# A change to a kernel

A Trainium2 kernel in Tile. Each change is traced through the code before it is run; then its result is given, and at the end why.

## The inputs

From the reference program:

~~~python
D_MODEL = 1024
BATCH = 1
SEQ = 128
DEPTH = 2
DEC_BATCH = 1
DEC_SEQ = 512
PAST_LEN = 128
GRID_W = 64
Q_BLOCK = 128
RMS_EPS = 1e-6
ROPE_THETA = 10000.0
MLA_HEADS = 8
MLA_NOPE = 64
MLA_ROPE = 32
MLA_V = 64
Q_LORA = 256
KV_LORA = 128
GQA_HEADS = 8
GQA_KV_HEADS = 2
GQA_HEAD_DIM = 64
POOL_WINDOWS = (2, 4, 8, 16)
POOL_GROUP = 128
POOL_WIDTH = POOL_GROUP * len(POOL_WINDOWS)
D_FF = 2816
N_BRANCH = 3
MLA_OUT = MLA_HEADS * MLA_V
GQA_OUT = GQA_HEADS * GQA_HEAD_DIM
IN_SPLITS = (Q_LORA, KV_LORA + MLA_ROPE, GQA_HEADS * GQA_HEAD_DIM, GQA_KV_HEADS * GQA_HEAD_DIM,
             GQA_KV_HEADS * GQA_HEAD_DIM, POOL_WIDTH, N_BRANCH * D_MODEL)
IN_COLS = Q_LORA + KV_LORA + MLA_ROPE + (GQA_HEADS + 2 * GQA_KV_HEADS) * GQA_HEAD_DIM + POOL_WIDTH + N_BRANCH * D_MODEL
kernel_name = "hybrid_diffusion_mla_gqa_pool_convffn_step"
~~~

The reference program's inputs, by name, type and shape:

~~~text
x_prompt: float32 [1, 128, 1024]
x_sample: float32 [1, 512, 1024]
c: float32 [1, 1024]
cache_mla_ckv: float32 [1, 2, 128, 128]
cache_mla_krope: float32 [1, 2, 128, 32]
cache_gqa_k: float32 [1, 2, 128, 2, 64]
cache_gqa_v: float32 [1, 2, 128, 2, 64]
c_ctx: float32 [1024]
w_ada: float32 [2, 1024, 6144]
b_ada: float32 [2, 6144]
g_norm_mix: float32 [2, 1024]
w_in: float32 [2, 1024, 4768]
g_q_a: float32 [2, 256]
w_q_b: float32 [2, 256, 768]
g_kv_a: float32 [2, 128]
w_kv_b: float32 [2, 128, 1024]
g_q_gqa: float32 [2, 64]
g_k_gqa: float32 [2, 64]
w_pool: float32 [2, 4, 128, 128]
pool_scale: float32 [2, 512]
w_br_a: float32 [2, 512, 1024]
w_br_b: float32 [2, 512, 1024]
w_br_c: float32 [2, 512, 1024]
w_out: float32 [2, 1024, 1024]
g_norm_ffn: float32 [2, 1024]
w_up: float32 [2, 1024, 5632]
conv_w: float32 [2, 3, 2816]
conv_b: float32 [2, 2816]
w_down: float32 [2, 2816, 1024]
g_final: float32 [1024]
~~~

## The kernel

This version passes the check below. Parts that the changes do not touch are left out, as marked.

~~~python
from contextlib import ExitStack
import numpy as np
import concourse.bass as bass
import concourse.tile as tile
from concourse import mybir
from concourse._compat import with_exitstack
F32 = mybir.dt.float32
F32R = mybir.dt.float32r
I32 = mybir.dt.int32
AF = mybir.ActivationFunctionType
ALU = mybir.AluOpType
AX = mybir.AxisListType
PSUM = bass.MemoryType.PSUM
DRAM = bass.MemoryType.DRAM
L = 2
D = 1024
KT = 8
P = 128
CTX = 128
LAT = 512
T = CTX + LAT
NK = T + 128
HT = T // 2
GRID_W = 64
EPS = 1e-6
THETA = 10000.0
# ... lines 27 to 33 stand in the diff
RSQRT_SEED = float(0x5F3759DF - 0x400000)
_INS = [
    "x_prompt", "x_sample", "c", "cache_mla_ckv", "cache_mla_krope", "cache_gqa_k", "cache_gqa_v",
    "c_ctx", "w_ada", "b_ada", "g_norm_mix", "w_in", "g_q_a", "w_q_b", "g_kv_a", "w_kv_b",
    "g_q_gqa", "g_k_gqa", "w_pool", "pool_scale", "w_br_a", "w_br_b", "w_br_c", "w_out",
    "g_norm_ffn", "w_up", "conv_w", "conv_b", "w_down", "g_final",
# ... lines 40 to 43 left out
def _rope_tables(dim):
    half = dim // 2
# ... lines 46 to 60 left out
def _constants():
# ... lines 62 to 80 left out
    out["k_selb"] = sb
    el = np.ones((P, 4, 8), f32)
    er = np.ones((P, 4, 8), f32)
    for g, w in enumerate(WINDOWS):
        for t in range(w // 2):
            el[:, g, t] = w / (t + w // 2)
        for i in range(w // 2 - 1):
            er[:, g, i] = w / (w - 1 - i)
# ... lines 89 to 94 stand in the diff
    def __iter__(self):
        return self
    def __next__(self):
        while self.gens:
            c = next(self.gens[0], None)
            if c is not None:
                return c
            self.gens.pop(0)
        raise StopIteration
class Kern:
    def __init__(self, tc, ins, outs, st):
        self.tc, self.nc, self.i, self.o = tc, tc.nc, ins, outs
        pool = lambda name, **k: st.enter_context(tc.tile_pool(name=name, bufs=1, **k))
        self.pc = pool("const")
        self.pw = pool("w")
        self.pg = pool("g")
# ... lines 111 to 116 stand in the diff
        self.n = 0
    def nm(self, s):
        self.n += 1
        return f"{s}_{self.n}"
    def phase(self, name):
        self.ph_name = name
        if self.ph is not None:
            self.ph.release()
            self.ph = None
        if name:
            self.ph = self.tc.alloc_tile_pool(name=self.nm(name), bufs=1, reuse_waits="tile")
    def psum(self, mode):
        if mode != self.psum_mode:
# ... lines 130 to 134 left out
            self.pp = self.tc.alloc_tile_pool(name=self.nm("ps" + mode), bufs=1, space=PSUM, reuse_waits="tile")
        self.dense_tag = "mm" if mode == "dense" else "d"
    def g(self, cols=T, dt=F32, name="g", x=False):
        n = NX.get(self.ph_name)
        if x and n:
            return self.ph.tile([P, PW], dt, tag="gx", bufs=n, name=self.nm(name))[:, :cols]
        return self.pg.tile([P, T], dt, tag="g", bufs=NG, name=self.nm(name))[:, :cols]
    def kt(self, cols=NK, dt=F32, name="k"):
        return self.ph.tile([P, NK], dt, tag="k", bufs=6 if self.ph_name == "A" else 5, name=self.nm(name))[:, :cols]
    def pt2(self, tag, bufs):
        return self.pp.tile([P, 2, 512], F32, tag=tag, bufs=bufs, name=self.nm(tag))
    def pt1(self, tag, bufs):
        return self.pp.tile([P, 512], F32, tag=tag, bufs=bufs, name=self.nm(tag))
    def mm(self):
        return self.pt2("mm", 3) if self.psum_mode == "dense" else self.pt2("s", 2)
    def sm(self):
# ... lines 151 to 162 stand in the diff
            for k in range(kt):
                nc.sync.dma_start(ws[:, k * n:k * n + n].rearrange("p (h d) -> p h d", h=h), src[:, k])
        nc.scalar.activation(wh[:, :sz], ws[:, :sz], AF.Copy)
        nc.vector.tensor_tensor(wl[:, :sz], ws[:, :sz], wh[:, :sz].bitcast(F32), ALU.subtract)
        return (wh[:, :sz].rearrange("p (k n) -> p k n", k=kt), wl[:, :sz].rearrange("p (k n) -> p k n", k=kt))
    def wsrc(self, name, l, r0, kt, c0, n):
        return self.i[name][l, r0:r0 + kt * P, c0:c0 + n].rearrange("(k p) n -> p k n", p=P)
    def win(self, l, c0, n=P):
        return self.weights(self.wsrc("w_in", l, 0, KT, c0, n), KT, n)
    def split(self, src, out=None):
        nc = self.nc
        hi, lo = out if out is not None else (self.g(dt=F32R, name="hi"), self.g(dt=F32R, name="lo"))
        nc.scalar.activation(hi, src, AF.Copy)
        nc.vector.tensor_tensor(lo, src, hi.bitcast(F32), ALU.subtract)
        return hi, lo
    def dense(self, w, acts, ev, m=P, wcol=0, tag=None):
        nc = self.nc
        wh, wl = w
        n = len(acts)
        tag = tag or self.dense_tag
        whole = tag != "d"
        for part in ((0, 1),) if whole else ((0,), (1,)):
            self.tiles += 1
            ps = self.mm() if whole else self.pt1("d", 1)
            for k, (ah, al) in enumerate(acts):
                a, b = wh[:, k, wcol:wcol + m], wl[:, k, wcol:wcol + m]
                for lhsT, r, first, last in ((a, ah, k == 0, False), (a, al, False, False), (b, ah, False, k == n - 1)):
                    for h in part:
                        dst = ps[:m, h, :HT] if whole else ps[:m, :HT]
                        nc.tensor.matmul(dst, lhsT, r[:, HT * h:HT * h + HT], start=first, stop=last)
                if k < n - 1:
                    yield 408 * len(part)
            if whole:
                ev(ps[:m, :, :HT], None)
            else:
# ... lines 198 to 203 stand in the diff
    @staticmethod
    def pieces(h):
        out = []
        for s, a, b, hh in ((0, 0, CTX, 0), (1, CTX, HT, 0), (1, HT, T, 1)):
            if h is None or h == hh:
# ... lines 209 to 238 stand in the diff
            self.nc.tensor.matmul(
                ps[:, h, :HT], self.selb[:, var, :], r[:, HT * h:HT * h + HT], start=True, stop=True)
        return ps[:, :, :HT]
# ... lines 242 to 300 stand in the diff
        self.g_fin = b[:, 30:38]
        self.conv_b = [b[:, 38 + 22 * l:60 + 22 * l] for l in range(L)]
        self.g_kg = [b[:, 84 + l:85 + l] for l in range(L)]
        self.conv_w = [cols[k].rearrange("p (t f) -> p t f", t=3) for k in "CD"]
        gs = ct("gs", [P, 6])
        nc.vector.tensor_scalar(gs[:, 0:4], b[:, 16:20], float(96 ** -0.5), None, ALU.mult)
# ... lines 307 to 337 stand in the diff
                    ps[32 * q:32 * q + 32, :256], self.csil[:, k, :], wv[:, :, q, :],
                    start=k == 0, stop=k == KT - 1, tile_position=(0, 32 * q),
                )
            yield 520
        tr = self.g(256, name="adat")
        nc.vector.transpose(tr, ps[:, :256])
        m = self.mod[l][:, 8 * v:8 * v + 8, :]
        nc.vector.tensor_tensor(
            m, tr.rearrange("p (t j) -> p t j", j=32)[:, :, 0:2],
            self.b_ada[l][:, 8 * v:8 * v + 8].unsqueeze(2).to_broadcast([P, 8, 2]), ALU.add,
        )
        if v in (1, 4):
            dst, gg = (self.sca[l], self.g_mix[l]) if v == 1 else (self.scf[l], self.g_ffn[l])
            nc.vector.scalar_tensor_tensor(
                dst, m, 1.0, gg.unsqueeze(2).to_broadcast([P, 8, 2]), ALU.add, ALU.mult
            )
        if v in (2, 5):
# ... lines 355 to 383 stand in the diff
                self.x[j][:, xs], ps[pi], gate[:, j, s:s + 1], self.x[j][:, xs], ALU.mult, ALU.add)
    def rope_tab(self, tab):
        out = []
        for k in ("cos", "sin"):
            t = self.g(LAT, name=k)
            self.nc.sync.dma_start(t, self.i[f"k_{k}{tab}"])
            out.append(t)
        self.tab = out
    def rope(self, a, swap, n=P):
        nc = self.nc
        cos, sin = self.tab
        lat = a[:n, CTX:T]
# ... lines 396 to 402 left out
        ps = self.sm()
# ... lines 404 to 411 left out
        ps = self.sm()
# ... lines 413 to 420 left out
    def ptiles(self):
        return (self.ph.tile([P, 5, 256], F32R, tag="pth", bufs=2, name=self.nm("pth")),
                self.ph.tile([P, 5, 256], F32R, tag="ptl", bufs=1, name=self.nm("ptl")))
# ... lines 424 to 433 left out
    def o_add(self, o, dst, row0):
# ... lines 435 to 438 left out
        rs = slice(row0, row0 + 64)
        nc.scalar.activation(tmp[rs], o[ob:ob + 64, :n], AF.Copy)
        nc.vector.tensor_tensor(dst[rs], o[rs, :n], tmp[rs], ALU.add)
    def attend(self, pairs, res):
# ... lines 443 to 448 left out
        def score(n):
# ... lines 450 to 453 left out
            sc, vl = got[j]
# ... lines 455 to 472 left out
        def trans(n):
            j, a, q = units[n]
            p = state[n]
            if a is None:
                hl = self.ptiles()
# ... lines 478 to 490 left out
        def value(n):
            j, a, q = units[n]
            sc, vl = got[j]
            if a is None:
                hl = state["pt%d" % n]
# ... lines 496 to 506 left out
            hl = state.pop("pt%d" % n)
# ... lines 508 to 530 left out
        for n, c0 in enumerate([C_GK] + [C_GQ + P * j for j in range(4)] + [C_GV]):
# ... lines 532 to 535 left out
    def gqa_prep(self, l, raw):
        nc, i = self.nc, self.i
        self.rope_tab("g")
        ps_n = self.sm()
        for n in range(5):
            sq = self.g(name="gsq", x=True)
# ... lines 542 to 555 left out
        for src, x0, x1 in ((pt[:, :T], 0, 10), (vc, 10, 12)):
# ... lines 557 to 593 left out
    def gqa_pair(self, j):
        nc = self.nc
        _, kd, v = self.gq
# ... lines 597 to 603 left out
        return [lambda ps, qsl, ksl, a=a: score(ps, qsl, ksl, a) for a in self.gqs[j]], [vl, vl]
        yield
    def mla_prep(self, l):
        nc, i = self.nc, self.i
# ... lines 608 to 622 stand in the diff
            self.win(l, C_KR, 32), self.h,
            lambda ps, h: nc.scalar.activation(self.half(kr[:32, :T], h), ps, AF.Copy), m=32)
        self.out_tr(kr[:32, 0:CTX], 32, self.o[3][0, l])
        self.rope(kr, 8, 32)
        self.in_tr(i["cache_mla_krope"][0, l], 32, kr[:32, T:NK])
        krh, krl = self.kt(dt=F32R, name="krh"), self.kt(dt=F32R, name="krl")
        self.split(kr[:32], out=(krh[:32], krl[:32]))
# ... lines 630 to 666 left out
    def mla_pair(self, l, j):
# ... lines 668 to 678 left out
        def evq(ps, h):
            for a in range(2):
                rows = nr[a]
# ... lines 682 to 684 left out
        yield from self.dense(wq, qn, evq, tag="s")
# ... lines 686 to 689 left out
        ps = self.mm()
# ... lines 691 to 696 left out
        for a in range(2):
            rows = nr[a]
# ... lines 699 to 726 left out
    def pool_mix(self, l, res):
        nc = self.nc
        late = None
        for gi, win in enumerate(WINDOWS):
# ... lines 731 to 733 left out
            def ev(ps, h):
                for s, xs, pi in self.pieces(h):
                    o = 8 if s == 0 else 16
                    nc.scalar.activation(u[:, xs.start + o:xs.stop + o], ps[pi], AF.Copy)
# ... lines 738 to 757 left out
            late = self.pool_out(l, gi, pl, res)
        yield from self.gate(l, 2, 0)
        yield from late
    def pool_out(self, l, gi, pl, res):
# ... lines 762 to 764 left out
        sc = self.pscale[l][:, gi:gi + 1]
# ... lines 766 to 771 left out
    def gate(self, l, bi, j):
        th = self.g(name="th", x=True)
        self.th[bi, j] = th
        yield from self.dense(
            self.win(l, C_GATE + D * bi + P * j), self.h,
            lambda ps, h: self.nc.scalar.activation(self.half(th, h), ps, AF.Tanh, scale=0.5))
    def branch(self, l, bi, wname, acts, m, first=False):
        nc = self.nc
        wb = None
        for j in range(KT):
            if (bi, j) not in self.th:
                yield from self.gate(l, bi, j)
            th = self.th.pop((bi, j))
            if j % 2 == 0:
                wb = self.weights(self.wsrc(wname, l, 0, 4, P * j, 256), 4, 256)
            if first:
                m.append(self.g(name="m"))
            dst = m[j] if first else th
            def ev(ps, h):
                nc.vector.scalar_tensor_tensor(self.half(dst, h), self.half(th, h), 1.0, ps, ALU.add, ALU.mult)
                if not first:
                    a = m[j] if h is None else self.half(m[j], h)
# ... lines 794 to 840 stand in the diff
        for j in range(KT):
            self.nc.sync.dma_start(self.xd[j], self.x[j])
        self.x = None
    def unspill(self):
# ... lines 845 to 864 stand in the diff
            pass
    def rest(self, side):
        while self.tiles:
            next(side)
        self.dense_tag = "s"
        self.all(side)
    @staticmethod
    def along(main, side, share):
        a = b = 0.0
        for c in main:
            a += c
            while b < share * a:
                d = next(side, None)
                if d is None:
                    share = 0.0
                    break
# ... lines 881 to 896 stand in the diff
            side = self.gqa_raw(l, raw)
            self.along(self.mla_prep(l), side, SHARE_P)
            while self.tiles:
                next(side)
            self.psum("att")
            self.along(self.attend([lambda j=j: self.mla_pair(l, j) for j in range(4)], ao), side, SHARE_A)
            self.rest(side)
            self.phase("B")
            self.psum("dense")
            side = Feed(self.gqa_prep(l, raw), ada)
            self.along(Feed(self.pool_mix(l, co), self.branch(l, 2, "w_br_c", co, m, first=True)), side, 0.25)
            while len(side.gens) > 1 or self.open:
                next(side)
            ah = [self.split(a) for a in ao]
            ao.clear()
            self.psum("att")
            side = self.branch(l, 0, "w_br_a", ah, m)
            self.along(self.attend([lambda j=j: self.gqa_pair(j) for j in range(4)], bo), side, SHARE_B)
# ... lines 915 to 941 stand in the diff
    Kern(tc, ins, outs, ctx).run()
def kernel(**inputs):
    import concourse.bacc as bacc
    from concourse.bass_utils import run_bass_kernel_spmd
# ... lines 946 to 949 left out
    for name, a in given.items():
        arrays[f"in_{name}"] = a
        ins[name] = nc.dram_tensor(f"in_{name}", a.shape, mybir.dt.from_np(a.dtype), kind="ExternalInput").ap()
    outs = [nc.dram_tensor(f"out_{n}", s, F32, kind="ExternalOutput").ap() for n, s in enumerate(_OUTS)]
# ... lines 954 to 957 left out
~~~

## The check

Each version is built for the chip and then run in the instruction-level simulator with its race detector on. The run must end, and the outputs must be finite and agree with the reference within bounds. A version can fail by a data race, a semaphore race, a deadlock, NaN or inf, wrong values, a read of memory that it has not written, or a refusal by the build. The simulator fills memory that was never written with NaN and refuses most reads of bytes that still belong to an earlier tile. Tile gives a tile its slot at its first write; tiles of one tag take their slots in the order in which the code first writes them, while other ready work may be reordered; a deadlock over slots is found when the kernel is built.

## Change 1, to the kernel above

~~~diff
--- before.py
+++ after.py
@@ -27,7 +27,7 @@
 HEADS = 8
 DFF = 2816
 NF = DFF // P
-CHUNKS = (8, 8, 6)
+CHUNKS = (9, 8, 5)
 WINDOWS = (2, 4, 8, 16)
 C_QA, C_CKV, C_KR, C_GQ, C_GK, C_GV, C_POOL, C_GATE = 0, 256, 384, 416, 928, 1056, 1184, 1696
 PW = 664
@@ -89,6 +89,16 @@
     out["k_edgel"] = el
     out["k_edger"] = er
     return out
+class WList:
+    def __init__(self, parts):
+        self.parts = [WPart(p) for p in parts]
+    def __iter__(self):
+        return iter(self.parts)
+class WPart:
+    def __init__(self, tiles):
+        self.tiles = tiles
+    def __getitem__(self, at):
+        return self.tiles[at[1]][:, at[2]]
 class Feed:
     def __init__(self, *gens):
         self.gens = list(gens)
@@ -111,6 +121,9 @@
         self.pd = pool("dr", space=DRAM)
         self.ph = self.pp = None
         self.psum_mode = None
+        self.hh, self.hl = [self.pg.tile([P, KT, T], F32R, name=t) for t in ("hh", "hl")]
+        self.h = [(self.hh[:, j], self.hl[:, j]) for j in range(KT)]
+        self.late = None
         self.th = {}
         self.tiles = 0
         self.ph_name = None
@@ -151,12 +164,11 @@
         return self.pt1("sm", 2) if self.psum_mode == "dense" else self.pt1("o", 1)
     def small(self, cols, tag, bufs=2):
         return self.pc.tile([P, cols], F32, tag=tag, bufs=bufs, name=self.nm(tag))
-    def weights(self, src, kt, n, h=None):
+    def weights(self, src, kt, n, h=None, out=None):
         nc = self.nc
         sz = kt * n
         ws = self.pw.tile([P, 1024], F32, tag="ws", bufs=NWS, name=self.nm("ws"))
-        wh = self.pw.tile([P, 1024], F32R, tag="wh", bufs=2, name=self.nm("wh"))
-        wl = self.pw.tile([P, 1024], F32R, tag="wl", bufs=2, name=self.nm("wl"))
+        wh, wl = out or [self.pw.tile([P, 1024], F32R, tag=t, bufs=2, name=self.nm(t)) for t in ("wh", "wl")]
         if h is None:
             nc.sync.dma_start(ws[:, :sz].rearrange("p (k n) -> p k n", k=kt), src)
         else:
@@ -198,6 +210,39 @@
                 ev(ps[:m, :HT], part[0])
             self.tiles -= 1
             yield 408 * len(part)
+    def dense_half(self, ps, w, acts, h, wcol=0, ev=None):
+        nc = self.nc
+        wh, wl = w
+        n = len(acts)
+        for k, (ah, al) in enumerate(acts):
+            a, b = wh[:, k, wcol:wcol + P], wl[:, k, wcol:wcol + P]
+            for lhsT, r, first, last in ((a, ah, k == 0, False), (a, al, False, False), (b, ah, False, k == n - 1)):
+                nc.tensor.matmul(ps, lhsT, r[:, HT * h:HT * h + HT], start=first, stop=last)
+            if k < n - 1:
+                yield 408
+        if ev:
+            ev(ps, h)
+        yield 408
+    def dense_first(self, jobs):
+        ps = [self.mm() for _ in jobs]
+        gens = []
+        for h in range(2):
+            gens = [self.dense_half(p[:, h, :HT], w, self.h, h, ev=ev) for p, (w, ev) in zip(ps, jobs)]
+            if h == 0:
+                for g in gens:
+                    yield from g
+                self.finish()
+        while gens:
+            for g in list(gens):
+                c = next(g, None)
+                if c is None:
+                    gens.remove(g)
+                else:
+                    yield c
+    def finish(self):
+        if self.late is not None:
+            self.all(self.late)
+            self.late = None
     @staticmethod
     def half(ap, h=None):
         return ap.rearrange("p (a b) -> p a b", a=2) if h is None else ap[:, HT * h:HT * h + HT]
@@ -209,30 +254,36 @@
                 sl = slice(a - HT * hh, b - HT * hh)
                 out.append((s, slice(a, b), (slice(None), hh, sl) if h is None else (slice(None), sl)))
         return out
-    def stat(self, ps, sq, var, first, last):
-        for q in range(4):
+    def stat(self, ps, sq, var, first, last, half=None):
+        c0 = 0 if half is None else 2 * half
+        for n in range(4 if half is None else 2):
+            q = c0 + n
             self.nc.tensor.matmul(
-                ps[32 * q:32 * q + 32, :160], self.seln[:, var, :], sq[:, 160 * q:160 * q + 160],
+                ps[32 * q:32 * q + 32, :160], self.seln[:, var, :], sq[:, 160 * n:160 * n + 160],
                 start=first, stop=last, tile_position=(0, 32 * q),
             )
-    def rsqrt(self, ps):
-        nc = self.nc
-        hv = self.small(160, "rs_v", 1)
-        r = self.small(160, "rs_r", 1)
-        t = self.small(160, "rs_t", 1)
-        nc.vector.tensor_scalar(hv, ps[:, :160], EPS, 0.5, ALU.add, ALU.mult)
-        nc.vector.tensor_scalar(r.bitcast(I32), hv.bitcast(I32), 1, None, ALU.logical_shift_right)
+    def rsqrt(self, ps, half=None):
+        nc = self.nc
+        rows = slice(0, P) if half is None else slice(64 * half, 64 * half + 64)
+        if half != 1:
+            self.rs = [self.small(160, n, 1) for n in ("rs_v", "rs_r", "rs_t")]
+        v, r, t = (a[rows] for a in self.rs)
+        nc.vector.tensor_scalar(v, ps[rows, :160], EPS, 0.5, ALU.add, ALU.mult)
+        to = []
+        for q in range(rows.start // 32, rows.stop // 32):
+            s = slice(32 * q - rows.start, 32 * q - rows.start + 32)
+            to.append((self.rdiag[32 * q:32 * q + 32, 160 * q:160 * q + 160], s))
+        self.newton(v, r, t, to)
+        return self.rdiag
+    def newton(self, v, r, t, to=None):
+        nc = self.nc
+        nc.vector.tensor_scalar(r.bitcast(I32), v.bitcast(I32), 1, None, ALU.logical_shift_right)
         nc.vector.tensor_scalar(r.bitcast(I32), r.bitcast(I32), -1.0, RSQRT_SEED, ALU.mult, ALU.add)
         for it in range(3):
             nc.vector.tensor_tensor(t, r, r, ALU.mult)
-            nc.vector.tensor_tensor(t, t, hv, ALU.mult)
-            if it < 2:
-                nc.vector.scalar_tensor_tensor(r, t, 1.5, r, ALU.subtract, ALU.mult, reverse0=True)
-        for q in range(4):
-            s = slice(32 * q, 32 * q + 32)
-            nc.vector.scalar_tensor_tensor(
-                self.rdiag[s, 160 * q:160 * q + 160], t[s], 1.5, r[s], ALU.subtract, ALU.mult, reverse0=True)
-        return self.rdiag
+            nc.vector.tensor_tensor(t, t, v, ALU.mult)
+            for dst, s in to if to and it == 2 else [(r, slice(None))]:
+                nc.vector.scalar_tensor_tensor(dst, t[s], 1.5, r[s], ALU.subtract, ALU.mult, reverse0=True)
     def bcast(self, r, var):
         ps = self.mm()
         for h in range(2):
@@ -242,59 +293,93 @@
     def setup(self):
         nc, i = self.nc, self.i
         ct = lambda name, shape: self.pc.tile(shape, F32, name=name)
+        vec = lambda ap: ap.rearrange("(k p) -> k p", p=P)
+        lvec = lambda ap: ap.rearrange("l (k p) -> (l k) p", p=P)
         self.ident = ct("ident", [P, P])
+        rows = {k: self.g(P, name="rows") for k in "EABCD"}
+        nc.sync.dma_start(rows["E"][0:8], vec(i["c"][0]))
+        nc.sync.dma_start(rows["E"][8:16], vec(i["c_ctx"]))
         nc.sync.dma_start(self.ident, i["k_ident"])
-        rows = {k: self.g(P, name="rows") for k in "ABCD"}
-        vec = lambda ap: ap.rearrange("(k p) -> k p", p=P)
-        nc.sync.dma_start(rows["A"][0:8], vec(i["c"][0]))
-        nc.sync.dma_start(rows["A"][8:16], vec(i["c_ctx"]))
-        nc.sync.dma_start(rows["A"][16:32], i["g_norm_mix"].rearrange("l (k p) -> (l k) p", p=P))
-        nc.sync.dma_start(rows["A"][32:128], i["b_ada"].rearrange("l (k p) -> (l k) p", p=P))
+        self.wa = {}
         xt = []
-        for t in range(5):
-            a = self.pw.tile([P, 1024], F32, tag="ws", bufs=NWS, name=self.nm("xt"))
-            nc.sync.dma_start(a, i["x_prompt"][0] if t == 0 else i["x_sample"][0, 128 * (t - 1):128 * t])
-            xt.append(a)
-            if t == 0:
-                self.seln = ct("seln", [P, 8, 32])
-                nc.sync.dma_start(self.seln, i["k_seln"])
-        b = rows["B"]
-        nc.sync.dma_start(b[0:16], i["g_norm_ffn"].rearrange("l (k p) -> (l k) p", p=P))
-        nc.sync.dma_start(b[16:20], i["g_q_a"].rearrange("l (k p) -> (l k) p", p=P))
-        nc.sync.dma_start(b[20:22], i["g_kv_a"])
-        nc.sync.dma_start(b[22:30], i["pool_scale"].rearrange("l (k p) -> (l k) p", p=P))
-        nc.sync.dma_start(b[30:38], vec(i["g_final"]))
-        nc.sync.dma_start(b[38:82], i["conv_b"].rearrange("l (k p) -> (l k) p", p=P))
+        for k in range(KT):
+            for v in (0, 1):
+                self.wa[v, k] = self.ada_w(0, v, k, self.ph, "wa", 11)
+            if k < 5:
+                a = self.ph.tile([P, D], F32, tag="xt", bufs=5, name=self.nm("xt"))
+                nc.sync.dma_start(a, i["x_prompt"][0] if k == 0 else i["x_sample"][0, P * (k - 1):P * k])
+                xt.append(a)
+        self.seln = ct("seln", [P, 8, 32])
+        nc.gpsimd.dma_start(self.seln, i["k_seln"])
+        a, b = rows["A"], rows["B"]
+        nc.gpsimd.dma_start(a[0:96], lvec(i["b_ada"]))
+        nc.gpsimd.dma_start(a[96:112], lvec(i["g_norm_mix"]))
+        self.selb = ct("selb", [P, 7, P])
+        nc.gpsimd.dma_start(self.selb, i["k_selb"])
+        nc.gpsimd.dma_start(b[0:16], lvec(i["g_norm_ffn"]))
+        nc.gpsimd.dma_start(b[16:20], lvec(i["g_q_a"]))
+        nc.gpsimd.dma_start(b[20:22], i["g_kv_a"])
+        nc.gpsimd.dma_start(b[22:30], lvec(i["pool_scale"]))
+        nc.gpsimd.dma_start(b[30:38], vec(i["g_final"]))
+        nc.gpsimd.dma_start(b[38:82], lvec(i["conv_b"]))
         for d in range(2):
-            nc.sync.dma_start(b[82:84, 64 * d:64 * d + 64], i["g_q_gqa"])
-            nc.sync.dma_start(b[84:86, 64 * d:64 * d + 64], i["g_k_gqa"])
+            nc.gpsimd.dma_start(b[82:84, 64 * d:64 * d + 64], i["g_q_gqa"])
+            nc.gpsimd.dma_start(b[84:86, 64 * d:64 * d + 64], i["g_k_gqa"])
         for l, k in ((0, "C"), (1, "D")):
-            nc.sync.dma_start(rows[k][0:66], i["conv_w"][l].rearrange("t (k p) -> (t k) p", p=P))
-        self.selb = ct("selb", [P, 7, P])
-        nc.sync.dma_start(self.selb, i["k_selb"])
+            nc.gpsimd.dma_start(rows[k][0:66], i["conv_w"][l].rearrange("t (k p) -> (t k) p", p=P))
         self.edgel = ct("edgel", [P, 4, 8])
-        nc.sync.dma_start(self.edgel, i["k_edgel"])
+        nc.gpsimd.dma_start(self.edgel, i["k_edgel"])
         self.edger = ct("edger", [P, 4, 8])
-        nc.sync.dma_start(self.edger, i["k_edger"])
+        nc.gpsimd.dma_start(self.edger, i["k_edger"])
+        self.rdiag = ct("rdiag", [P, T])
+        nc.gpsimd.memset(self.rdiag, 0.0)
         cols = {}
-        for k, n in (("A", 128), ("B", 86), ("C", 66), ("D", 66)):
-            ps = self.sm()
+        def columns(k, n):
+            ps = self.mm()[:, 0]
             nc.tensor.transpose(ps[:, :n], rows[k][0:n], self.ident[:n, :n])
             cols[k] = ct("cols" + k, [P, n])
             nc.vector.tensor_copy(cols[k], ps[:, :n])
-            if k == "A":
-                self.csil = ct("csil", [P, 8, 32])
-                nc.gpsimd.memset(self.csil, 0.0)
-                th = self.small(16, "cth", 1)
-                nc.scalar.activation(th, cols["A"][:, 0:16], AF.Tanh, scale=0.5)
-                nc.vector.scalar_tensor_tensor(th, th, 1.0, cols["A"][:, 0:16], ALU.add, ALU.mult)
-                nc.vector.tensor_scalar(self.csil[:, :, 1], th[:, 0:8], 0.5, None, ALU.mult)
-                nc.vector.tensor_scalar(self.csil[:, :, 0], th[:, 8:16], 0.5, None, ALU.mult)
+        columns("E", 16)
+        self.csil = ct("csil", [P, 8, 32])
+        nc.vector.memset(self.csil, 0.0)
+        th = self.small(16, "cth", 1)
+        nc.scalar.activation(th, cols["E"], AF.Tanh, scale=0.5)
+        nc.vector.scalar_tensor_tensor(th, th, 1.0, cols["E"], ALU.add, ALU.mult)
+        nc.vector.tensor_scalar(self.csil[:, :, 1], th[:, 0:8], 0.5, None, ALU.mult)
+        nc.vector.tensor_scalar(self.csil[:, :, 0], th[:, 8:16], 0.5, None, ALU.mult)
+        self.mod = [ct(f"mod{l}", [P, 48, 2]) for l in range(L)]
+        self.sca = [ct(f"sca{l}", [P, 8, 2]) for l in range(L)]
+        self.scf = [ct(f"scf{l}", [P, 8, 2]) for l in range(L)]
+        self.g1h = [ct(f"g1h{l}", [P, 8, 2]) for l in range(L)]
+        self.g2h = [ct(f"g2h{l}", [P, 8, 2]) for l in range(L)]
+        self.x = [self.g(name="x") for _ in range(KT)]
+        def tokens(t):
+            for q in range(2):
+                ps = self.mm()[:, 0]
+                for j in range(4):
+                    k = 4 * q + j
+                    nc.tensor.transpose(ps[:, P * j:P * j + P], xt[t][:, P * k:P * k + P], self.ident)
+                for j in range(4):
+                    dst = self.x[4 * q + j][:, P * t:P * t + P]
+                    if j % 2:
+                        nc.vector.tensor_copy(dst, ps[:, P * j:P * j + P])
+                    else:
+                        nc.scalar.activation(dst, ps[:, P * j:P * j + P], AF.Copy)
+            yield
+        ada = [self.ada(0, v) for v in (0, 1)]
+        for k in range(KT):
+            for a in ada:
+                next(a)
+            if k < 5:
+                self.all(tokens(k))
+            if k == 1:
+                columns("A", 112)
+            if k == 5:
+                for n, c in (("B", 86), ("C", 66), ("D", 66)):
+                    columns(n, c)
         a, b = cols["A"], cols["B"]
-        self.rdiag = ct("rdiag", [P, T])
-        nc.gpsimd.memset(self.rdiag, 0.0)
-        self.g_mix = [a[:, 16 + 8 * l:24 + 8 * l] for l in range(L)]
-        self.b_ada = [a[:, 32 + 48 * l:80 + 48 * l] for l in range(L)]
+        self.g_mix = [a[:, 96 + 8 * l:104 + 8 * l] for l in range(L)]
+        self.b_ada = [a[:, 48 * l:48 + 48 * l] for l in range(L)]
         self.g_ffn = [b[:, 8 * l:8 * l + 8] for l in range(L)]
         self.g_kv = [b[:, 20 + l:21 + l] for l in range(L)]
         self.pscale = [b[:, 22 + 4 * l:26 + 4 * l] for l in range(L)]
@@ -307,31 +392,27 @@
         nc.vector.tensor_scalar(gs[:, 4:6], b[:, 82:84], 0.125, None, ALU.mult)
         self.g_qa = [gs[:, 2 * l:2 * l + 2] for l in range(L)]
         self.g_qg = [gs[:, 4 + l:5 + l] for l in range(L)]
-        self.mod = [ct(f"mod{l}", [P, 48, 2]) for l in range(L)]
-        self.sca = [ct(f"sca{l}", [P, 8, 2]) for l in range(L)]
-        self.scf = [ct(f"scf{l}", [P, 8, 2]) for l in range(L)]
-        self.g1h = [ct(f"g1h{l}", [P, 8, 2]) for l in range(L)]
-        self.g2h = [ct(f"g2h{l}", [P, 8, 2]) for l in range(L)]
-        self.x = [self.g(name="x") for _ in range(KT)]
-        for t in range(5):
-            for q in range(2):
-                ps = self.sm()
-                for j in range(4):
-                    k = 4 * q + j
-                    nc.tensor.transpose(ps[:, 128 * j:128 * j + 128], xt[t][:, 128 * k:128 * k + 128], self.ident)
-                for j in range(4):
-                    dst = self.x[4 * q + j][:, 128 * t:128 * t + 128]
-                    if j % 2:
-                        nc.vector.tensor_copy(dst, ps[:, 128 * j:128 * j + 128])
-                    else:
-                        nc.scalar.activation(dst, ps[:, 128 * j:128 * j + 128], AF.Copy)
+        for a in ada:
+            self.all(a)
+        for h in range(2):
+            ps = self.sm()
+            for j in range(KT):
+                self.x_stat(j, ps, h)
+            self.finish()
+            self.late = self.norm(h, ps, self.sca[0], self.mod[0][:, 0:8])
+            next(self.late)
+    def ada_w(self, l, v, k, pool, tag, bufs):
+        w = pool.tile([P, D], F32, tag=tag, bufs=bufs, name=self.nm("wa"))
+        self.nc.sync.dma_start(w, self.i["w_ada"][l, P * k:P * k + P, D * v:D * v + D])
+        return w
     def ada(self, l, v):
         nc = self.nc
         ps = self.sm()
         self.open = True
         for k in range(KT):
-            w = self.pw.tile([P, 1024], F32, tag="ws", bufs=NWS, name=self.nm("wa"))
-            nc.sync.dma_start(w, self.i["w_ada"][l, P * k:P * k + P, 1024 * v:1024 * v + 1024])
+            w = self.wa.pop((v, k), None) if l == 0 else None
+            if w is None:
+                w = self.ada_w(l, v, k, self.pw, "ws", NWS)
             wv = w.rearrange("p (t q j) -> p t q j", q=4, j=32)
             for q in range(4):
                 nc.tensor.matmul(
@@ -355,29 +436,32 @@
             nc.vector.tensor_scalar((self.g1h if v == 2 else self.g2h)[l], m, 0.5, None, ALU.mult)
         self.open = False
         yield 0
-    def x_stat(self, j, ps):
-        sq = self.g(name="sq")
-        self.nc.scalar.activation(sq, self.x[j], AF.Square)
-        self.stat(ps, sq, 0, j == 0, j == KT - 1)
-    def htile(self):
-        return [self.pg.tile([P, KT, T], F32R, tag=t, bufs=1, name=self.nm(t)) for t in ("hh", "hl")]
-    def norm_bcast(self, ps):
-        r = self.rsqrt(ps)
-        rb = self.g(name="rb")
-        self.nc.scalar.activation(self.half(rb), self.bcast(r, 0), AF.Copy)
-        return rb
-    def modulate(self, rb, sc, sh):
-        nc = self.nc
-        hh, hl = self.htile()
+    def x_stat(self, j, ps, h):
+        sq = self.g(HT, name="sq")
+        self.nc.scalar.activation(sq, self.half(self.x[j], h), AF.Square)
+        self.stat(ps, sq, 0, j == 0, j == KT - 1, h)
+    def norm(self, h, ps, sc, sh):
+        r = self.rsqrt(ps, h)
+        yield
+        b = self.sm()[:, :HT]
+        self.nc.tensor.matmul(b, self.selb[:, 0, :], r[:, HT * h:HT * h + HT], start=True, stop=True)
+        if h == 0:
+            self.rb = self.g(name="rb")
+        self.nc.scalar.activation(self.half(self.rb, h), b, AF.Copy)
+        self.modulate(sc, sh, h)
+    def modulate(self, sc, sh, h):
+        nc = self.nc
+        o = HT * h
         for j in range(KT):
-            t = self.g(name="ht")
-            for s, sl in ((0, slice(0, CTX)), (1, slice(CTX, T))):
+            t = self.g(HT, name="ht")
+            hh, hl = self.h[j]
+            for s, sl, _ in self.pieces(h):
+                tl = slice(sl.start - o, sl.stop - o)
                 nc.vector.scalar_tensor_tensor(
-                    t[:, sl], self.x[j][:, sl], sc[:, j, s:s + 1], rb[:, sl], ALU.mult, ALU.mult)
-                nc.scalar.activation(hh[:, j, sl], t[:, sl], AF.Identity, bias=sh[:, j, s:s + 1])
+                    t[:, tl], self.x[j][:, sl], sc[:, j, s:s + 1], self.rb[:, sl], ALU.mult, ALU.mult)
+                nc.scalar.activation(hh[:, sl], t[:, tl], AF.Identity, bias=sh[:, j, s:s + 1])
                 nc.vector.scalar_tensor_tensor(
-                    hl[:, j, sl], t[:, sl], sh[:, j, s:s + 1], hh[:, j, sl].bitcast(F32), ALU.add, ALU.subtract)
-        self.h = [(hh[:, j], hl[:, j]) for j in range(KT)]
+                    hl[:, sl], t[:, tl], sh[:, j, s:s + 1], hh[:, sl].bitcast(F32), ALU.add, ALU.subtract)
     def residual(self, j, ps, h, gate):
         for s, xs, pi in self.pieces(h):
             self.nc.vector.scalar_tensor_tensor(
@@ -608,15 +692,19 @@
         self.rope_tab("m")
         ps_n = self.sm()
         raw = []
+        jobs = []
         for n, c0 in enumerate((C_QA, C_QA + P, C_CKV)):
             a = self.g(name="qraw") if n < 2 else self.kt(name="ckvraw")
             sq = self.g(name="qsq")
-            def ev(ps, h, a=a, sq=sq):
+            def ev(ps, h, a=a, sq=sq, n=n):
                 nc.scalar.activation(self.half(sq, h), ps, AF.Square)
                 nc.vector.tensor_copy(self.half(a[:, :T], h), ps)
-            yield from self.dense(self.win(l, c0), self.h, ev)
-            self.stat(ps_n, sq, (1, 1, 2)[n], n == 0, n == 2)
+                if h:
+                    self.stat(ps_n, sq, (1, 1, 2)[n], n == 0, n == 2)
+            jobs.append((self.win(l, c0), ev))
             raw.append(a)
+        yield from self.dense_first(jobs)
+        self.spill()
         r = self.rsqrt(ps_n)
         kr = self.kt(name="kr")
         yield from self.dense(
@@ -794,47 +882,81 @@
                     b = th if h is None else self.half(th, h)
                     nc.vector.tensor_tensor(a, a, b, ALU.add)
             yield from self.dense(wb, acts, ev, wcol=P * (j % 2))
-    def out_proj(self, l, m, ps_n):
-        hh, hl = self.htile()
-        mh = [self.split(a, out=(hh[:, j], hl[:, j])) for j, a in enumerate(m)]
-        for j in range(KT):
-            w = self.weights(self.wsrc("w_out", l, 0, KT, P * j, P), KT, P)
-            yield from self.dense(w, mh, lambda ps, h: self.residual(j, ps, h, self.g1h[l]))
-            self.x_stat(j, ps_n)
-    def ffn(self, l, ps_n):
+    def project(self, srcs, kt, acts, gate, after, put, stat):
+        ws = []
+        for h in range(2):
+            st = self.sm()
+            for j in range(KT):
+                if h == 0:
+                    ws.append(self.weights(srcs(j), kt, P, out=put(j)))
+                yield from self.dense_half(
+                    self.mm()[:, h, :HT], ws[j], acts, h, ev=lambda ps, h: self.residual(j, ps, h, gate))
+                stat(j, st, h)
+                if j == 2:
+                    self.finish()
+            self.late = after(h, st)
+            next(self.late)
+    def out_proj(self, l, m, after):
+        mh = [self.split(a, out=b) for a, b in zip(m, self.h)]
+        put = lambda j: [self.ph.tile([P, D], F32R, tag="wr", bufs=16, name=self.nm("wr")) for _ in range(2)]
+        yield from self.project(
+            lambda j: self.wsrc("w_out", l, 0, KT, P * j, P), KT, mh, self.g1h[l], after, put, self.x_stat)
+    def ffn(self, l, after, stat):
         nc = self.nc
         f0 = 0
         fa = lambda cols, tag: self.ph.tile([P, 644], F32, tag=tag, bufs=2, name=self.nm(tag))[:, :cols]
         cw = self.conv_w[l]
+        wup = lambda c0: self.weights(self.wsrc("w_up", l, 0, KT, c0, P), KT, P)
+        def gate(f):
+            gp = fa(643, "gp")
+            for c0 in (0, 129, 642):
+                nc.gpsimd.memset(gp[:, c0:c0 + 1], 0.0)
+            u2 = self.g(name="u2")
+            def ev(ps, h):
+                for s, xs, pi in self.pieces(h):
+                    nc.scalar.activation(gp[:, xs.start + 1 + s:xs.stop + 1 + s], ps[pi], AF.Copy)
+                if h == 0:
+                    return
+                y, th = fa(641, "y"), fa(641, "fth")
+                nc.vector.tensor_scalar(
+                    y, gp[:, 0:641], cw[:, 0, f:f + 1], self.conv_b[l][:, f:f + 1], ALU.mult, ALU.add)
+                nc.vector.scalar_tensor_tensor(y, gp[:, 1:642], cw[:, 1, f:f + 1], y, ALU.mult, ALU.add)
+                nc.vector.scalar_tensor_tensor(y, gp[:, 2:643], cw[:, 2, f:f + 1], y, ALU.mult, ALU.add)
+                nc.scalar.activation(th, y, AF.Tanh, scale=0.5)
+                nc.vector.scalar_tensor_tensor(u2[:, 0:CTX], th[:, 0:CTX], 1.0, y[:, 0:CTX], ALU.add, ALU.mult)
+                nc.vector.scalar_tensor_tensor(u2[:, CTX:T], th[:, 129:641], 1.0, y[:, 129:641], ALU.add, ALU.mult)
+            return u2, ev
+        def value(u2):
+            return lambda ps, h: nc.vector.tensor_tensor(self.half(u2, h), self.half(u2, h), ps, ALU.mult)
+        u = lambda: self.ph.tile([P, T], F32R, tag="u", bufs=20, name=self.nm("u"))
         for ci, nf in enumerate(CHUNKS):
             us = []
             for f in range(f0, f0 + nf):
-                gp = fa(643, "gp")
-                for c0 in (0, 129, 642):
-                    nc.gpsimd.memset(gp[:, c0:c0 + 1], 0.0)
-                def ev(ps, h):
-                    for s, xs, pi in self.pieces(h):
-                        nc.scalar.activation(gp[:, xs.start + 1 + s:xs.stop + 1 + s], ps[pi], AF.Copy)
-                yield from self.dense(self.weights(self.wsrc("w_up", l, 0, KT, P * f, P), KT, P), self.h, ev)
-                y = fa(641, "y")
-                nc.vector.tensor_scalar(y, gp[:, 0:641], cw[:, 0, f:f + 1], self.conv_b[l][:, f:f + 1], ALU.mult, ALU.add)
-                nc.vector.scalar_tensor_tensor(y, gp[:, 1:642], cw[:, 1, f:f + 1], y, ALU.mult, ALU.add)
-                nc.vector.scalar_tensor_tensor(y, gp[:, 2:643], cw[:, 2, f:f + 1], y, ALU.mult, ALU.add)
-                th = fa(641, "fth")
-                nc.scalar.activation(th, y, AF.Tanh, scale=0.5)
-                u2 = self.g(name="u2")
-                nc.vector.scalar_tensor_tensor(u2[:, 0:CTX], th[:, 0:CTX], 1.0, y[:, 0:CTX], ALU.add, ALU.mult)
-                nc.vector.scalar_tensor_tensor(u2[:, CTX:T], th[:, 129:641], 1.0, y[:, 129:641], ALU.add, ALU.mult)
-                yield from self.dense(
-                    self.weights(self.wsrc("w_up", l, 0, KT, DFF + P * f, P), KT, P), self.h,
-                    lambda ps, h: nc.vector.tensor_tensor(self.half(u2, h), self.half(u2, h), ps, ALU.mult))
-                us.append(self.split(u2, out=[
-                    self.ph.tile([P, T], F32R, tag="u", bufs=20, name=self.nm("u")) for _ in range(2)]))
-            for j in range(KT):
-                w = self.weights(self.wsrc("w_down", l, P * f0, nf, P * j, P), nf, P)
-                yield from self.dense(w, us, lambda ps, h: self.residual(j, ps, h, self.g2h[l]))
-                if ci == len(CHUNKS) - 1:
-                    self.x_stat(j, ps_n)
+                if f == 0:
+                    a, b = gate(0), gate(1)
+                    held = []
+                    yield from self.dense_first([
+                        (wup(0), a[1]), (wup(P), b[1]), (wup(DFF), lambda ps, h: held.append((ps, h)))])
+                    for ps, h in held:
+                        value(a[0])(ps, h)
+                    u2 = a[0]
+                else:
+                    if f == 1:
+                        u2 = b[0]
+                    else:
+                        u2, ev = gate(f)
+                        yield from self.dense(wup(P * f), self.h, ev)
+                    yield from self.dense(wup(DFF + P * f), self.h, value(u2))
+                us.append(self.split(u2, out=[u(), u()]))
+            src = lambda j: self.wsrc("w_down", l, P * f0, nf, P * j, P)
+            if ci < len(CHUNKS) - 1:
+                for j in range(KT):
+                    ws = [self.weights(src(j)[:, k:k + n], n, P) for k, n in ((0, 8), (8, nf - 8)) if n > 0]
+                    w = [[w[b][:, k % 8] for w in ws for k in range(w[b].shape[1])] for b in range(2)]
+                    yield from self.dense(WList(w), us, lambda ps, h: self.residual(j, ps, h, self.g2h[l]))
+            else:
+                put = lambda j: (u(), self.g(dt=F32R, name="wdl"))
+                yield from self.project(src, nf, us, self.g2h[l], after, put, stat)
             f0 += nf
     def spill(self):
         self.xd = self.pd.tile([KT, P, T], F32, name=self.nm("xd"), tag="xd")
@@ -845,20 +967,50 @@
         self.x = [self.g(name="x") for _ in range(KT)]
         for j in range(KT):
             self.nc.sync.dma_start(self.x[j], self.xd[j])
-    def final(self, ps_n):
-        nc = self.nc
-        rb = self.norm_bcast(ps_n)
-        for j in range(KT):
-            nc.vector.scalar_tensor_tensor(self.x[j], self.x[j], self.g_fin[:, j:j + 1], rb, ALU.mult, ALU.mult)
-        for t in range(5):
+    def fin_stat(self, j, ps, h):
+        sq = self.g(384, name="sq")
+        self.nc.scalar.activation(sq[:, :HT], self.half(self.x[j], h), AF.Square)
+        v = sq.rearrange("p (b q t) -> p b q t", b=3, q=4)
+        for q in range(4):
+            n = 3 if q < 2 else 2
+            self.nc.tensor.matmul(
+                ps[32 * q:32 * q + 32, :32 * n], self.seln[:, 0, :], v[:, :n, q, :],
+                start=j == 0, stop=j == KT - 1, tile_position=(0, 32 * q))
+    def final(self, h, st):
+        nc = self.nc
+        if h == 0:
+            self.rs = [self.small(160, n, 1) for n in ("rs_v", "rs_r", "rs_t")]
+            nc.gpsimd.memset(self.rs[0][64:P, 64:96], 1.0)
+            self.gdiag = self.ph.tile([P, D], F32, tag="gd", bufs=1, name="gdiag")
+            for j in range(KT):
+                nc.gpsimd.tensor_scalar(
+                    self.gdiag[:, P * j:P * j + P], self.ident, self.g_fin[:, j:j + 1], 1.0, ALU.mult, ALU.mult)
+        v, r, t = (a[:, :96] for a in self.rs)
+        for rows, c in ((slice(0, P), slice(0, 64)), (slice(0, 64), slice(64, 96))):
+            nc.vector.tensor_scalar(v[rows, c], st[rows, c], EPS, 0.5, ALU.add, ALU.mult)
+        self.newton(v, r, t)
+        if h == 0:
+            yield
+        blocks = [(0, P), (P, P), (2 * P, 64)]
+        pss = []
+        for c0, n in blocks:
             ps = self.mm()
             for j in range(KT):
-                nc.tensor.transpose(
-                    ps[:, j // 4, P * (j % 4):P * (j % 4) + P], self.x[j][:, P * t:P * t + P], self.ident)
-            o = self.pw.tile([P, 1024], F32, tag="ws", bufs=NWS, name=self.nm("yo"))
-            nc.scalar.activation(o[:, 0:512], ps[:, 0], AF.Copy)
-            nc.vector.tensor_copy(o[:, 512:1024], ps[:, 1])
-            nc.sync.dma_start(self.o[0][0] if t == 0 else self.o[1][0, P * (t - 1):P * t], o)
+                nc.tensor.matmul(
+                    ps[:n, j // 4, P * (j % 4):P * (j % 4) + P], self.x[j][:, HT * h + c0:HT * h + c0 + n],
+                    self.gdiag[:, P * j:P * j + P], start=True, stop=True)
+            pss.append(ps)
+        nc.vector.transpose(t, r)
+        lat = self.o[1][0]
+        for b, (c0, n) in enumerate(blocks):
+            o = self.pw.tile([P, D], F32, tag="ws", bufs=NWS, name=self.nm("yo"))
+            s = t[:n, 32 * b:32 * b + 1]
+            dst = self.o[0][0] if h + b == 0 else lat[HT * h + c0 - CTX:HT * h + c0 - CTX + n]
+            nc.scalar.activation(o[:n, 0:512], pss[b][:n, 0], AF.Copy, scale=s)
+            nc.sync.dma_start(dst[:, 0:512], o[:n, 0:512])
+            nc.vector.tensor_scalar(o[:n, 512:1024], pss[b][:n, 1], s, None, ALU.mult)
+            nc.sync.dma_start(dst[:, 512:1024], o[:n, 512:1024])
+        yield
     @staticmethod
     def all(gen):
         for _ in gen:
@@ -881,16 +1033,9 @@
                 b += d
     def run(self):
         self.psum("dense")
+        self.phase("S")
         self.setup()
-        ps_n = self.sm()
-        for j in range(KT):
-            self.x_stat(j, ps_n)
-        for v in (0, 1):
-            self.all(self.ada(0, v))
         for l in range(L):
-            rb = self.norm_bcast(ps_n)
-            self.modulate(rb, self.sca[l], self.mod[l][:, 0:8])
-            self.spill()
             ada = Feed(*[self.ada(0, v) for v in (2, 3, 4)]) if l == 0 else iter(())
             raw, ao, bo, co, m = [], [], [], [], []
             self.phase("A")
@@ -915,27 +1060,27 @@
             self.rest(side)
             self.psum("dense")
             bh = [self.split(a) for a in bo]
-            self.phase(None)
+            self.phase("O")
             self.along(self.branch(l, 1, "w_br_b", bh, m), ada, 0.2)
             self.all(ada)
             self.unspill()
-            ps_n = self.sm()
-            self.all(self.out_proj(l, m, ps_n))
-            rb = self.norm_bcast(ps_n)
-            self.modulate(rb, self.scf[l], self.mod[l][:, 24:32])
+            ffn_norm = lambda h, ps: self.norm(h, ps, self.scf[l], self.mod[l][:, 24:32])
+            mix_norm = lambda h, ps: self.norm(h, ps, self.sca[l + 1], self.mod[l + 1][:, 0:8])
+            last = l == L - 1
+            self.all(self.out_proj(l, m, ffn_norm))
             self.phase("F")
-            ps_n = self.sm()
             ada = Feed(self.ada(0, 5), *[self.ada(1, v) for v in range(6)]) if l == 0 else iter(())
-            self.along(self.ffn(l, ps_n), ada, 0.1)
+            self.along(self.ffn(l, self.final if last else mix_norm, self.fin_stat if last else self.x_stat), ada, 0.15)
             self.all(ada)
+            if last:
+                self.finish()
             self.phase(None)
-        self.final(ps_n)
         self.psum(None)
 NG = 22
 NX = {"A": 7, "B": 11}
 NWS = 3
-SHARE_P = 1.0
-SHARE_A = 0.3
+SHARE_P = 0.35
+SHARE_A = 0.38
 SHARE_B = 1.0
 @with_exitstack
 def hybrid_step(ctx: ExitStack, tc, ins, outs):
~~~

### Trace

1. Hunks in order.
- CHUNKS becomes (9, 8, 5), still 22 f tiles.
- `WList`/`WPart` index a list of per-k weight slices.
- `self.hh`, `self.hl` become permanent tiles; `self.h` is fixed in `__init__`; `self.late` is added.
- `weights` gains `out`; tags `wh` and `wl` keep `bufs=2`.
- `dense_half`, `dense_first` and `finish` are added.
- `stat`, `rsqrt`, `newton`, `x_stat`, `norm` and `modulate` work per half of 320 columns.
- `setup` uses phase "S" with tags `wa` (11) and `xt` (5), and many gpsimd DMAs.
- `mla_prep` uses `dense_first` on three jobs, then spills.
- `project`, `out_proj` (tag `wr`, 16) and `ffn` (tag `u`, 20) are rewritten.
- `fin_stat` and `final` use `gdiag`.
- `run` leaves a half norm in `self.late`; SHARE_P is 0.35.

2. Chunks. With nf = 9, the slices are (0, 8) and (8, 1). `w[b].shape[1]` gives 8 then 1, and `k % 8` runs 0..7. `wh[:, k, wcol:wcol + m]` reaches `WPart.__getitem__`, where `at[1]` is k and `at[2]` the column slice. Nine entries match nine `us`. With nf = 8 the second part has n = 0 and is filtered. This closes.

3. Setup. Both `ada` generators hold the two `sm` slots while `columns` and `tokens` use `mm`. Sixteen `wa` tiles pass through 11 slots in k order; `ada` consumes (0,k) and (1,k) in the same order. Column A holds 96 rows of b_ada and 16 of g_norm_mix, agreeing with `48 * l` and `96 + 8 * l`. It is read only after both loops. `csil` is zeroed on Vector before its writes. No fault.

4. Half norm. `stat` for half 1 writes partitions 64..127. `rsqrt` rows 64..127 read exactly these, and q = 2, 3 give `s` of 0..31 and 32..63 within the slice. rdiag columns 320..639 are filled before the half-1 broadcast. For half 0 the other quadrants of those columns hold the memset zeros. PSUM groups sit in distinct quadrants, and each bank × quadrant has its own first matmul. Good.

5. State on entering l = 0. The loop over h in `setup` does: h = 0 statistics, `finish()` with nothing pending, `self.late = self.norm(0,...)`, `next` (rsqrt only). Then h = 1 statistics, `finish()` which traces `modulate(...,0)`, then `self.late = self.norm(1,...)` and `next`. So at the end `hh[:, :, 0:320]` and `hl` likewise are written, while columns 320..639 have no writer yet. The writer is the pending `self.late`.

6. Who runs that writer? `dense_first` calls `self.finish()` only after all half-0 generators: 3 × 8 yields of 408. Can anything read half 1 earlier? `run` does `self.along(self.mla_prep(l), side, SHARE_P)` with `side = self.gqa_raw(l, raw)`. In `along`, the first main yield gives a = 408, share × a = 142.8, b = 0, so `next(side)` runs at once. The body of `gqa_raw` is partly left out, but its loop is over column starts C_GK, C_GQ.., C_GV of w_in, and the `while self.tiles: next(side)` loop shows that it uses `dense`, the routine that counts `tiles`. The only printed input for these columns is `self.h`.

7. That `dense` in dense mode has `dense_tag` "mm", hence whole, part (0, 1). Its k = 0 matmuls read `r[:, HT * h:HT * h + HT]` for h = 0 and 1, so columns 320..639 of `self.h[0]` are read before the code that writes them. At l = 0 these bytes were never written; at l = 1 they hold the previous contents. Later side yields before `finish` do the same for k = 1, 2, ... (about five by then). By itself this would be a read of unwritten memory.

8. Does the build get that far? Slots of `wh`: `jobs` calls `self.win` three times before any matmul: w0, w1 take the two slots, w2 waits for w0. The side's weights w3 come fourth in code order, so w3 waits for a further release, of w1 or w2.

9. First writes of tag `mm` in code order: p0 (job 0, k = 0), then pS (side, k = 0, after the first yield), then p1, then p2. pS's first write needs w3. w3 needs w2 placed in w0's slot and then w1 or w2 released. w1 is released only after p1's half-1 matmuls. p1 may not be first written before pS, as tiles of one tag keep code order. So pS → w3 → w1 → p1 → pS is a cycle.

10. Is there a second route out, through w2 being released first? w2 is used by p2, which also follows pS in the `mm` order. The route is closed too. Moreover w0's release needs job 0's half-1 matmuls, which read the output of `modulate(...,1)`; that write comes after the side's reads of the same bytes, so it waits on pS, which waits on w3, which waits on w2 and w0. This cycle holds independently of the `mm` order.

11. Would the scheduler's freedom help? Other ready work may be reordered, but every member of both cycles is blocked by a data dependency, a slot or the code order within a tag. Nothing ready frees one.

12. Remaining places. In `ffn`, `dense_first` also holds three weight sets, but the side is `ada`, which uses `sm` and `ws` and does not read `self.h`. w2 waits for w0, whose half-1 matmuls come after `finish` and need no w2, so that place is workable. In `project`, `finish()` at j = 2 on h = 1 overwrites columns 0..319 of `self.h` while half-1 matmuls read 320..639: disjoint. Tag `u` in the last chunk: 10 + 8 = 18 of 20.

13. Space in phase F of the last layer: g 22 × 2560 = 56320; hh, hl 40960; w 7 × 4096 = 28672; u 51200; gp/y/fth 6 × 2576 = 15456; gd 4096; sum 196704. Printed constants: ident 512, seln 1024, selb 3584, rdiag 2560, edges 256, csil 1024, mod 768, eight small 512, cols 1384, gs 24, rs 1920, cth 64; sum 13632. The total is 210336 against about 208 KiB. It fits by about 2,500 bytes before padding and any left-out small tiles, so a space refusal remains possible.

14. `final`: `gdiag` is SBUF, written on GpSimd, with no PSUM operand. `v[64:P, 64:96]` is preset to 1.0, so Newton has finite input. The transposed t gives column 32b per token. Closes.

15. Weighing. The slot cycle in the `mla_prep`/`gqa_raw` interleave holds on every schedule and is met at build time, before the simulator could see the unwritten half of `self.h`. The forecast is a deadlock found at the build. Behind it stands the unwritten read.

Verdict before the run: it deadlocks (chance of passing: 4 in 100).

### Result

The version deadlocked.

~~~text
DeadlockException: Deadlock detected!
Tile wh_105_543 (needed by I-546, InstActivation from kernel.py::177) is waiting for a slot of tag 'wh' of pool 'w' (bufs=2); all of that tag's slots are held by wh_100_535, wh_95_527.
Tile itr_507_2805 (needed by I-2806, InstDMACopy from kernel.py::634) is waiting for a slot of tag 'itr' of pool 'const' (bufs=2); all of that tag's slots are held by itr_141_937, itr_148_955.
Tile ws_134_853 (needed by I-856, InstDMACopy from kernel.py::173) is waiting for a slot of tag 'ws' of pool 'w' (bufs=3); all of that tag's slots are held by ws_104_542, ws_111_555, ws_125_794.
If the tiles on a line above must be live at the same time, raise bufs= for their tag or give some of them another tag.
  line 1099, in kernel: with tile.TileContext(nc) as tc:
~~~

## Trying a fix

Steps 6 to 10 found this fault. In name order `wh_95_527` and `wh_100_535` are w0 and w1, `wh_105_543` is w2, and `ws_111_555` is likely the side's w3. The side must start only after `dense_first` has traced `finish()` and the half-1 matmuls.

~~~diff
--- before.py
+++ after.py
@@ -704,5 +704,5 @@
             jobs.append((self.win(l, c0), ev))
             raw.append(a)
-        yield from self.dense_first(jobs)
+        yield sum(self.dense_first(jobs))
         self.spill()
         r = self.rsqrt(ps_n)
~~~

The whole of `dense_first` is now traced before `along` can advance the side, so half 1 of `self.h` is written ahead of its reads, and job 0 can release w0 for w2. The summed cost, 48 times 408, is still credited to the side. The `mm` count is three, with no side tile among them. Risks: the two `wh` slots rely on reordering, the side comes as a burst, and space in phase F is tight. A pass is likelier than not. Chance of passing: 66 in 100.

The patched version deadlocked.

~~~text
DeadlockException: Deadlock detected!
Tile wh_105_543 (needed by I-546, InstActivation from kernel.py::177) is waiting for a slot of tag 'wh' of pool 'w' (bufs=2); all of that tag's slots are held by wh_100_535, wh_95_527.
Tile itr_507_2805 (needed by I-2806, InstDMACopy from kernel.py::634) is waiting for a slot of tag 'itr' of pool 'const' (bufs=2); all of that tag's slots are held by itr_141_937, itr_148_955.
Tile ws_134_853 (needed by I-856, InstDMACopy from kernel.py::173) is waiting for a slot of tag 'ws' of pool 'w' (bufs=3); all of that tag's slots are held by ws_104_542, ws_120_755, ws_125_812.
If the tiles on a line above must be live at the same time, raise bufs= for their tag or give some of them another tag.
  line 1099, in kernel: with tile.TileContext(nc) as tc:
~~~

### A second try, on top of the first

The first patch fell short: with the side deferred, `wh_105_543`, w2, still waits for `wh_95_527` and `wh_100_535`, w0 and w1. A second cycle remains inside `dense_first`. Half 0 of job 2 ends in `ev`, whose Square first writes the third `qsq`, a tile of tag `g`. `finish()` follows, and `modulate` first writes its `ht` tiles, also of tag `g`. Code order within the tag makes `ht` wait for that `qsq`, hence for w2; w2 waits for w0 or w1, whose half-1 matmuls need `modulate`. The `itr` and `ws` lines likely follow from this. A repair has to take the third `qsq` out of the order of `g`; tag `gx` of phase A does so without new space. In `ffn`, the third job already postpones its work through `held`.

~~~diff
--- before.py
+++ after.py
@@ -696,5 +696,5 @@
         for n, c0 in enumerate((C_QA, C_QA + P, C_CKV)):
             a = self.g(name="qraw") if n < 2 else self.kt(name="ckvraw")
-            sq = self.g(name="qsq")
+            sq = self.g(name="qsq", x=n == 2)
             def ev(ps, h, a=a, sq=sq, n=n):
                 nc.scalar.activation(self.half(sq, h), ps, AF.Square)
~~~

The `ht` tiles now follow only the tiles of jobs 0 and 1 in tag `g`, which need w0 and w1 alone. Half 1 can be written, w0 ends, and w2 gets its slot. The new tile is 640 of 664 columns wide, takes one of seven `gx` slots and is free after its `stat`. Risks: left-out users of `gx`, the side's burst, and later faults that no run has reached. Chance of passing: 66 in 100.

The patched version passed the check.

The pass confirms the two patches together; the second alone was not run, nor was the patched version run on a chip. It cures the fault. The second try's "A repair has to take the third `qsq` out of the order of `g`" is too strict: another tag for the `ht` tiles, or `finish()` called before job 2's `ev`, would break the same path; neither was run. The first try's "Steps 6 to 10 found this fault" was incomplete: those steps lack the path through tag `g`, and the side's reads rest on the left-out body of `gqa_raw`. Given up is stepping the side inside `dense_first` in `mla_prep`. No further place needed mending.

## Why change 1 failed

Tile keeps the first writes of one tag in code order, so a tile of a deferred writer waits behind any tile of its tag that the code writes earlier. If that earlier tile needs a slot which only the deferred work can free, no order exists. Before the change `modulate` had finished before `mla_prep`, and `dense` took one weight set at a time, through both halves. The second deadlock shows that this needs no side.

On a chip. The build stops while the instructions are being ordered, so no program exists and nothing reaches a chip.

The trace in hindsight. The forecast of a deadlock was right, and steps 8 and 10 name the slots at fault: three sets for two, with job 0 unable to release. The trace missed the path through tag `g`, which needs no side and held after the first try. One detail is false, with no bearing on the forecast: step 1 says that `fin_stat` uses `gdiag`, but only `final` does; `fin_stat` uses `self.seln`. Step 9's cycle is not the state reported: it supposes "w2 placed in w0's slot", while w0 still held it. Steps 6, 7, 9 and 10 rest on the left-out body of `gqa_raw`; whether its cycle alone would stop the build was not run. Recounted: 24 yields give 9792, share 3427.2, so five side calls of 816 would precede `finish()`. In the patched version the side comes after `finish()`, so step 7's unwritten read is gone. Step 12's `ffn` place, unedited with three sets in `wh`, is workable there, and step 13's space doubt is settled: it fits.

To carry over. When a matmul routine is split into halves over several jobs, count the weight sets alive at once against `bufs`, then follow what the first release needs, including deferred work whose tiles share a tag with outputs of a later job.
